# Sliding-window rope: the half-swap of query and key rows moved from the tensor engine to ScalarE row-block copies

A Trainium2 kernel in raw Bass, reviewed for correctness before it was run.

## The reference

~~~python
import jax, jax.numpy as jnp
from jax import lax
import numpy as np
D_MODEL = 1024
BATCH = 1
SEQ = 512
DEPTH = 2
MLA_HEADS = 8
MLA_Q_LORA = 256
MLA_KV_LORA = 128
MLA_NOPE = 64
MLA_ROPE = 32
MLA_V = 64
SWA_HEADS = 8
SWA_KV_HEADS = 2
SWA_HEAD_DIM = 64
SWA_WINDOW = 128
SB_HEADS = 8
SB_HEAD_DIM = 64
D_FF = 4 * D_MODEL
BLOCK = 128
ROPE_THETA = 10000.0
EPS = 1e-6
N_BRANCHES = 3
MIX_A = MLA_HEADS * MLA_V
MIX_B = SWA_HEADS * SWA_HEAD_DIM
MIX_C = SB_HEADS * SB_HEAD_DIM
SPLIT_SIZES = (
    MLA_Q_LORA, MLA_KV_LORA, MLA_ROPE,
    SWA_HEADS * SWA_HEAD_DIM, SWA_KV_HEADS * SWA_HEAD_DIM, SWA_KV_HEADS * SWA_HEAD_DIM,
    SB_HEADS * SB_HEAD_DIM, SB_HEADS * SB_HEAD_DIM, SB_HEADS * SB_HEAD_DIM,
    N_BRANCHES * D_MODEL,
)
IN_WIDTH = sum(SPLIT_SIZES)
SPLIT_POINTS = [int(v) for v in np.cumsum(SPLIT_SIZES)[:-1]]
kernel_name = "hybrid_mla_swa_sinks_stickbreak_gated"
def rms_norm(x, g):
    xf = x.astype(jnp.float32)
    y = xf * lax.rsqrt(jnp.mean(xf * xf, axis=-1, keepdims=True) + EPS)
    return (y * g.astype(jnp.float32)).astype(x.dtype)
def rope(x, positions):
    d = x.shape[-1]
    inv = 1.0 / (ROPE_THETA ** (jnp.arange(0, d, 2, dtype=jnp.float32) / d))
    ang = positions.astype(jnp.float32)[..., None] * inv
    cos = jnp.cos(ang)[:, :, None, :]
    sin = jnp.sin(ang)[:, :, None, :]
    xf = x.astype(jnp.float32)
    x1, x2 = xf[..., : d // 2], xf[..., d // 2:]
    return jnp.concatenate([x1 * cos - x2 * sin, x2 * cos + x1 * sin], axis=-1).astype(x.dtype)
def to_blocks(t):
    b, s = t.shape[:2]
    return jnp.moveaxis(t.reshape(b, s // BLOCK, BLOCK, *t.shape[2:]), 1, 0)
def from_blocks(t):
    t = jnp.moveaxis(t, 0, 1)
    return t.reshape(t.shape[0], t.shape[1] * t.shape[2], *t.shape[3:])
def mla_branch(c_q, c_kv, k_rope, positions, g_q_lat, g_kv_lat, w_uq, w_ukv):
    B, S, _ = c_q.shape
    q = (rms_norm(c_q, g_q_lat) @ w_uq).reshape(B, S, MLA_HEADS, MLA_NOPE + MLA_ROPE)
    q_nope = q[..., :MLA_NOPE]
    q_pe = rope(q[..., MLA_NOPE:], positions)
    kv = (rms_norm(c_kv, g_kv_lat) @ w_ukv).reshape(B, S, MLA_HEADS, MLA_NOPE + MLA_V)
    k_nope, v = kv[..., :MLA_NOPE], kv[..., MLA_NOPE:]
    k_pe = rope(k_rope[:, :, None, :], positions)[:, :, 0]
    scale = (MLA_NOPE + MLA_ROPE) ** -0.5
    key_pos = jnp.arange(S)
    def block(args):
        qn, qp, i = args
        s = (jnp.einsum('bqhd,bkhd->bhqk', qn, k_nope, preferred_element_type=jnp.float32)
             + jnp.einsum('bqhd,bkd->bhqk', qp, k_pe, preferred_element_type=jnp.float32)) * scale
        q_pos = i * BLOCK + jnp.arange(BLOCK)
        s = jnp.where(key_pos[None, :] <= q_pos[:, None], s, -jnp.inf)
        p = jax.nn.softmax(s, axis=-1).astype(v.dtype)
        return jnp.einsum('bhqk,bkhd->bqhd', p, v)
    out = lax.map(block, (to_blocks(q_nope), to_blocks(q_pe), jnp.arange(S // BLOCK)))
    return from_blocks(out).reshape(B, S, MIX_A)
def swa_branch(q, k, v, positions, sinks):
    B, S, _ = q.shape
    G = SWA_HEADS // SWA_KV_HEADS
    n = S // BLOCK
    q = rope(q.reshape(B, S, SWA_HEADS, SWA_HEAD_DIM), positions)
    k = rope(k.reshape(B, S, SWA_KV_HEADS, SWA_HEAD_DIM), positions)
    v = v.reshape(B, S, SWA_KV_HEADS, SWA_HEAD_DIM)
    qb = q.reshape(B, n, BLOCK, SWA_KV_HEADS, G, SWA_HEAD_DIM)
    def band(t):
        tb = t.reshape(B, n, BLOCK, *t.shape[2:])
        prev = jnp.pad(tb, ((0, 0), (1, 0), (0, 0), (0, 0), (0, 0)))[:, :-1]
        return jnp.concatenate([prev, tb], axis=2)
    kb, vb = band(k), band(v)
    s = jnp.einsum('bnqkgd,bnskd->bnkgqs', qb, kb, preferred_element_type=jnp.float32) * SWA_HEAD_DIM ** -0.5
    qi = jnp.arange(BLOCK)[:, None] + BLOCK
    si = jnp.arange(2 * BLOCK)[None, :]
    diff = qi - si
    valid = (diff >= 0) & (diff < SWA_WINDOW)
    blk = jnp.arange(n)
    valid = valid[None] & ((blk[:, None, None] > 0) | (si[None] >= BLOCK))
    s = jnp.where(valid[None, :, None, None], s, -jnp.inf)
    sink = sinks.astype(jnp.float32).reshape(SWA_KV_HEADS, G)[None, None, :, :, None, None]
    m = jnp.maximum(jnp.max(s, axis=-1, keepdims=True), sink)
    p = jnp.exp(s - m)
    p = (p / (jnp.sum(p, axis=-1, keepdims=True) + jnp.exp(sink - m))).astype(v.dtype)
    o = jnp.einsum('bnkgqs,bnskd->bnqkgd', p, vb)
    return o.reshape(B, S, MIX_B)
def stick_breaking_branch(q, k, v):
    B, S, _ = q.shape
    q = q.reshape(B, S, SB_HEADS, SB_HEAD_DIM)
    k = k.reshape(B, S, SB_HEADS, SB_HEAD_DIM)
    v = v.reshape(B, S, SB_HEADS, SB_HEAD_DIM)
    scale = SB_HEAD_DIM ** -0.5
    key_pos = jnp.arange(S)
    def block(args):
        qb, i = args
        z = jnp.einsum('bqhd,bkhd->bhqk', qb, k, preferred_element_type=jnp.float32) * scale
        q_pos = i * BLOCK + jnp.arange(BLOCK)
        before = key_pos[None, :] < q_pos[:, None]
        log_1m_beta = jnp.where(before, jax.nn.log_sigmoid(-z), 0.0)
        tail = lax.cumsum(log_1m_beta, axis=3, reverse=True) - log_1m_beta
        a = jnp.where(before, jnp.exp(jax.nn.log_sigmoid(z) + tail), 0.0).astype(v.dtype)
        return jnp.einsum('bhqk,bkhd->bqhd', a, v)
    out = lax.map(block, (to_blocks(q), jnp.arange(S // BLOCK)))
    return from_blocks(out).reshape(B, S, MIX_C)
def hybrid_layer(x, positions, g_mix_pre, w_in, b_gate, g_q_lat, g_kv_lat, w_uq, w_ukv, swa_sinks,
                 w_o_mla, w_o_swa, w_o_sb, w_out, g_mix_post, g_mlp_pre, w_up, w_down, g_mlp_post):
    B, S, D = x.shape
    h = rms_norm(x, g_mix_pre)
    proj = h @ w_in
    (c_q, c_kv, k_rope, q_swa, k_swa, v_swa, q_sb, k_sb, v_sb, gate_logits) = jnp.split(proj, SPLIT_POINTS, axis=-1)
    o_a = mla_branch(c_q, c_kv, k_rope, positions, g_q_lat, g_kv_lat, w_uq, w_ukv) @ w_o_mla
    o_b = swa_branch(q_swa, k_swa, v_swa, positions, swa_sinks) @ w_o_swa
    o_c = stick_breaking_branch(q_sb, k_sb, v_sb) @ w_o_sb
    gates = jax.nn.sigmoid((gate_logits + b_gate).astype(jnp.float32)).astype(x.dtype)
    gates = gates.reshape(B, S, N_BRANCHES, D)
    mixed = gates[:, :, 0] * o_a + gates[:, :, 1] * o_b + gates[:, :, 2] * o_c
    x = x + rms_norm(mixed @ w_out, g_mix_post)
    h = rms_norm(x, g_mlp_pre)
    u = jnp.square(jax.nn.relu(h @ w_up))
    return x + rms_norm(u @ w_down, g_mlp_post)
def setup_inputs(seed: int = 0) -> dict:
    key = jax.random.key(seed)
    ks = jax.random.split(key, 24)
    f32 = jnp.float32
    def dense(k, fan_in, fan_out):
        return jax.random.normal(k, (DEPTH, fan_in, fan_out), f32) * fan_in ** -0.5
    def gain(k, n):
        return 1.0 + 0.05 * jax.random.normal(k, (DEPTH, n), f32)
    x = jax.random.normal(ks[0], (BATCH, SEQ, D_MODEL), f32)
    start = jax.random.randint(ks[1], (BATCH, 1), 0, 1024, dtype=jnp.int32)
    positions = start + jnp.arange(SEQ, dtype=jnp.int32)[None, :]
    return {
        "x": x,
        "positions": positions,
        "g_mix_pre": gain(ks[2], D_MODEL),
        "w_in": dense(ks[3], D_MODEL, IN_WIDTH),
        "b_gate": 0.02 * jax.random.normal(ks[4], (DEPTH, N_BRANCHES * D_MODEL), f32),
        "g_q_lat": gain(ks[5], MLA_Q_LORA),
        "g_kv_lat": gain(ks[6], MLA_KV_LORA),
        "w_uq": dense(ks[7], MLA_Q_LORA, MLA_HEADS * (MLA_NOPE + MLA_ROPE)),
        "w_ukv": dense(ks[8], MLA_KV_LORA, MLA_HEADS * (MLA_NOPE + MLA_V)),
        "swa_sinks": 0.5 * jax.random.normal(ks[9], (DEPTH, SWA_HEADS), f32),
        "w_o_mla": dense(ks[10], MIX_A, D_MODEL),
        "w_o_swa": dense(ks[11], MIX_B, D_MODEL),
        "w_o_sb": dense(ks[12], MIX_C, D_MODEL),
        "w_out": dense(ks[13], D_MODEL, D_MODEL),
        "g_mix_post": gain(ks[14], D_MODEL),
        "g_mlp_pre": gain(ks[15], D_MODEL),
        "w_up": dense(ks[16], D_MODEL, D_FF),
        "w_down": dense(ks[17], D_FF, D_MODEL),
        "g_mlp_post": gain(ks[18], D_MODEL),
    }
def reference(x, positions, g_mix_pre, w_in, b_gate, g_q_lat, g_kv_lat, w_uq, w_ukv, swa_sinks,
              w_o_mla, w_o_swa, w_o_sb, w_out, g_mix_post, g_mlp_pre, w_up, w_down, g_mlp_post):
    for l in range(DEPTH):
        x = hybrid_layer(x, positions, g_mix_pre[l], w_in[l], b_gate[l], g_q_lat[l], g_kv_lat[l],
                         w_uq[l], w_ukv[l], swa_sinks[l], w_o_mla[l], w_o_swa[l], w_o_sb[l], w_out[l],
                         g_mix_post[l], g_mlp_pre[l], w_up[l], w_down[l], g_mlp_post[l])
    return x
_drawn_inputs = setup_inputs
def setup_inputs(seed=0):
    import zlib
    import numpy as np
    out = dict(_drawn_inputs(seed))
    spreads = {}
    factors = {'b_gate': 7.508, 'g_q_lat': 5.988, 'g_kv_lat': 3.084, 'swa_sinks': 7.632}
    for name, (base, spread) in spreads.items():
        noise = np.random.default_rng([zlib.crc32(name.encode()), seed]).standard_normal(out[name].shape)
        drawn = base * np.exp(spread * noise) if base else spread * noise
        out[name] = __import__('jax').numpy.asarray(drawn.astype(out[name].dtype))
    for name, factor in factors.items():
        out[name] = (out[name] * factor).astype(out[name].dtype)
    return out
~~~

## The kernel before

This version passed the check below.

Parts that the change does not touch are left out, as marked.

~~~python
from contextlib import ExitStack
import concourse.bass as bass
import numpy as np
from concourse import mybir
ALU = mybir.AluOpType
ACT = mybir.ActivationFunctionType
F32 = mybir.dt.float32
F32R = mybir.dt.float32r
I32 = mybir.dt.int32
P = 128
DEPTH, D, SEQ = 2, 1024, 512
HEADS, HEAD = 8, 64
ROPE_DIM, Q_LORA, KV_LORA = 32, 256, 128
D_FF = 4096
WINDOW = 128
EPS = 1e-6
THETA = 10000.0
EPS_ROW = EPS * 1024 / 128
KT = D // P
NB = SEQ // P
PAIRS = HEADS // 2
CH = KT * P
GROUPS = D_FF // D
RING = 4
HALF = 5
ALL, HALF_A, HALF_B = slice(0, SEQ), slice(0, SEQ // 2), slice(SEQ // 2, SEQ)
HALVES = (HALF_A, HALF_B)
# ... lines 28 to 67 left out
ORDER = order()
T = {tile: k for k, (tile, _) in enumerate(ORDER)}
TILES = len(T)
C = {}
# ... lines 72 to 74 left out
CHUNKS = len(C)
LAST = [max(T[tile] for tile, chunk in ORDER if chunk and C[chunk] == c) for c in range(CHUNKS)]
SIDE_CHUNKS = [l * CHUNKS + C[name] for l in range(DEPTH) for name in (("latent", 0), ("latent", 1), ("up", 0, 0), ("up", 0, 1))
               if l or name[0] == "up"]
FETCHED = []
# ... lines 80 to 84 left out
IN_RING = [gc for gc in range(DEPTH * CHUNKS) if gc not in SIDE_CHUNKS]
RING_AT = {gc: n for n, gc in enumerate(IN_RING)}
WIDTH = [4 * P if name == ("mla_v",) else (3 - name[1] % 2) * P if name[0] == "mla" else CH for name in C]
OUT_CHUNKS = [C["out", t] for t in range(KT)]
SIDE = [("latent", 2), ("up", 0, 2)]
LAST_HALF = [("out", KT - 1, 1), ("down", GROUPS - 1, KT - 1, 1)]
FIRST = [(0, 1), (1, 2), (2, 4), (4, 8)]
APART = [("mla_k", 0)] + [("mla_v", j) for j in range(NB - 1)]
G = {tile: k for k, tile in enumerate(tile for tile in T if tile not in SIDE + LAST_HALF + APART)}
V_PRE, V_GATE, V_Q, V_KV, V_POST, V_MPRE, V_MPOST, V_SINK = 0, 8, 32, 34, 35, 43, 51, 59
VECS = V_SINK + HEADS
IDENT, SWAP, NEG_TRI, NEG_ONE, ONE, MASK_CAUSAL, MASK_PREV, MASK_STRICT, NEG_PART, TRI01 = range(10)
N_CONST = 10 * P
TRIG = 4 * 4
PI_BELOW = 3.1415925
BIG = 1e30
TWO_PI = float(2 * np.pi)
# ... lines 102 to 109 left out
CAUSAL = [(0, 0, 512, 0, 0), (1, 128, 384, 1, 0), (3, 384, 128, 1, 384), (2, 256, 256, 2, 0)]
BANDED = [(0, 0, 256, 0, 0), (1, 128, 256, 0, 256), (2, 256, 256, 1, 0), (3, 384, 128, 1, 256)]
CAUSAL_COLS, BANDED_COLS = 1280, 896
POST, MPRE, MPOST = range(3)
SQUARES = 2 * KT - HALF
SQUARED_AT = (0, SQUARES, SQUARES + KT)
SUMMED_AT = (0, SQUARES - 2, SQUARES - 2 + KT - 1)
SUM_OF = {(POST, 0): 3, (POST, 1): 4, (MPRE, 0): 5, (MPOST, 0): 6, (MPOST, 1): 7}
SUMS_PRIOR = (0, 5, 6)
# ... lines 119 to 124 left out
def trunk(nc, A_x, A_pos, A_w, A_vec, A_const, A_trig, A_first, out):
    x_spill = nc.dram_tensor("x_spill", (P, KT, SEQ), F32).ap()
    now = [0]
    with ExitStack() as ctx:
# ... lines 129 to 135 left out
        def sem(name):
            return ctx.enter_context(nc.semaphore(name))
# ... lines 138 to 149 left out
        b_less = place("b_less", [P, DEPTH * KT], F32)
        def vec(i, rows=slice(0, P), layer=None):
            col = (now[0] if layer is None else layer) * VECS + i
            return vec_all[rows, col:col + 1]
# ... lines 154 to 206 left out
        cst_f = place("cst_f", [P, N_CONST], F32, r1)
        pos_i = place("pos_i", [P, SEQ], I32, r1 + 16384 + 14336)
        r3 = at[0]
        at[0] += 24576
# ... lines 211 to 218 left out
        bp_lo = place("bp_lo", [P, BANDED_COLS], F32R, r3 + 7168)
        bmx = [place("bmx0", [P, SEQ], F32R, r1 + 16384 + 14336), place("bmx1", [P, SEQ], F32R, r3 + 10752)]
        bmxr = [place(f"bmxr{s}", [P, SEQ], F32R, r3 + 12800 + 2048 * s) for s in range(2)]
        of = place("of", [P, SEQ], F32, r3 + 20480)
        dn = place("dn", [P, SEQ], F32, r3 + 22528)
        sq = place("sq", [P, 2, SEQ], F32, r3)
        acc = place("acc", [P, SEQ], F32, r3 + 4096)
        rs0 = place("rs0", [P, SEQ], F32, r3 + 8192)
        rst = place("rst", [P, SEQ], F32, r3 + 10240)
        rstd = place("rstd", [P, SEQ], F32, r3 + 12288)
        rsq = place("rsq", [P, SEQ], F32, r3 + 14336)
        hf = place("hf", [P, 3, SEQ], F32, r3 + 16384)
        gate = place("gate", [P, 2, SEQ], F32, r3 + 20480)
        relu = place("relu", [P, 2, SEQ], F32, r2 + 32768)
        usq = place("usq", [P, 2, SEQ], F32, r3 + 18432)
        cf = place("cf", [P, 3, SEQ], F32, r1 + 16384)
        ra = place("ra", [P, SEQ], F32, r1 + 16384 + 6144)
        rb = place("rb", [P, SEQ], F32, r1 + 16384 + 8192)
        rp_hi = place("rp_hi", [P, SEQ], F32R, r1 + 16384 + 10240)
        rp_lo = place("rp_lo", [P, SEQ], F32R, r1 + 16384 + 12288)
        tables = [place(f"tt{i}", [P, SEQ], F32, r1 + 16384 + (10240, 12288, 2048)[i]) for i in range(3)]
        cos_r, sin_r = cf[:, 1, :], cf[:, 2, :]
        COS, SIN, QPE = (tab[:, i, :] for i in range(3))
        mqf = place("mqf", [P, SEQ], F32, r1 + 16384 + 14336)
        bank = [ctx.enter_context(nc.psum_tensor(f"bank{i}", [P, SEQ], F32)) for i in range(8)]
        proj, score = bank[0:2], bank[2:5]
        pv_bank, rot_bank, norm_bank = bank[6], bank[7], bank[7]
        side_bank = bank[3]
        band = [[bank[2], bank[3]], [bank[4], bank[5]]]
        stick = [[(bank[2], 0), (bank[3], 0), (bank[4], 0)], [(bank[5], 0), (bank[7], 0), (bank[4], 256)]]
        STICK_COLS = (512, 512, 256)
        vec_loaded, angles_loaded, const_loaded = sem("vec_loaded"), sem("angles_loaded"), sem("const_loaded")
        x_loaded = [sem(f"x_loaded{t}") for t in range(KT)]
        first_loaded = [sem(f"first_loaded{i}") for i in range(len(FIRST))]
        first_hi, first_lo = sem("first_hi"), sem("first_lo")
        ones_set, warmed = sem("ones_set"), sem("array_warmed")
        const_set = sem("const_set")
        angle_set = sem("angle_set")
# ... lines 257 to 284 left out
        scaled_y = signal("scaled_y", 16)
        res = signal("residual", 16)
        rsq_set = signal("rsq_set", 1)
        y_rsq = signal("y_rsq", 8)
        kr_part = signal("kr_part", 1)
        kr_sum = signal("kr_sum", 1)
        kr_hi = signal("kr_hi", 2)
        kr_lo = signal("kr_lo", 2)
        mq_f = signal("mla_q_f", 8)
        mq_h = signal("mla_q_hi", 8)
        mq_l = signal("mla_q_lo", 8)
        mk_h = signal("mla_k_hi", 8)
        mk_l = signal("mla_k_lo", 4)
        mv_h = signal("mla_v_hi", 4)
        mv_l = signal("mla_v_lo", 4)
        mk_free = signal("first_key_out", 1)
        mv_ones = signal("mla_v_ones", 2)
        trig_r = signal("trig_scaled", 2)
        rp_h = signal("rope_in_hi", 5)
        rp_l = signal("rope_in_lo", 5)
        rot = signal("rotated", 5)
        rot_used = signal("rot_used", 5)
        rp_sum = signal("rope_sum", 5)
        rpo_h = signal("rope_out_hi", 5)
        rpo_l = signal("rope_out_lo", 5)
        wv_h = signal("swa_v_hi", 1)
        wv_ones = signal("swa_v_ones", 2)
        sbh = signal("sb_in_hi", 12)
        sbl = signal("sb_in_lo", 8)
        score_full = signal("score_full", 60)
        shared_half = signal("shared_half", 4)
        shift = signal("score_shifted", 40)
        mx_step = signal("max_step", 64)
        mx_all = signal("max_all", 16)
        p_exp = signal("p_exp", 40)
        p_h = signal("p_hi_ready", 24)
        p_l = signal("p_lo_ready", 24)
        pv_full = signal("pv_full", 24)
        pv_free = signal("pv_free", 24)
# ... lines 324 to 410 left out
        with nc.Block() as block:
# ... lines 412 to 444 left out
            def _(pe):
                def three(o, pairs, start=True, last=True, mm=None):
                    n = len(pairs)
                    for i, ((a, al), (b, bl)) in enumerate(pairs):
# ... lines 449 to 593 left out
                def mla_v(j):
                    c, name = C["mla_v",], ("mla_v", j)
                    s, tok = chunk_at(c), slice(j * P, (j + 1) * P)
                    pe.wait_ge(*wlo(c + 1))
                    if j == NB - 1:
                        take_bank(name)
                    three(v_bank(j)[:, :], [((ckn_hi[:, tok], ckn_lo[:, tok]),
                                             (w_hi[:, s, 0:SEQ], w_lo[:, s, 0:SEQ]))]).then_inc(full.sem, 1)
                def mla_scores(h):
                    s = h % 2
                    pe.wait_ge(*mq_l(h + 1))
                    pe.wait_ge(*k_freed(h - s))
                    if h < 2:
                        pe.wait_ge(*kr_lo(h + 1))
                    if h:
                        pe.wait_ge(*p_exp(banks_of(h)))
                    scores(CAUSAL, [(b, 0) for b in score],
                           lambda j: (mk_hi[:, s, j * P:(j + 1) * P], mk_lo[:, s, j * P:(j + 1) * P]),
                           lambda q0, w: (mq_hi[:, s, q0:q0 + w], mq_lo[:, s, q0:q0 + w]))
                def mla_values(h):
                    if h == 0:
                        pe.wait_ge(*mv_l(NB))
                        pe.wait_ge(*mv_ones(2))
                    own = slice(h % 2, h % 2 + 2)
                    values(h, CAUSAL, lambda j: (mv_hi[:, j, h // 2, own, :], mv_lo[:, j, h // 2, own, :]))
                def rotate(n):
                    pe.wait_ge(*rp_l(n + 1))
                    if n:
                        pe.wait_ge(*rot_used(n))
                    pe.matmul(rot_bank[:, :], cst[:, SWAP, :], rp_hi[:, :], start=True, stop=False)
                    pe.matmul(rot_bank[:, :], cst[:, SWAP, :], rp_lo[:, :], start=False, stop=True)\
                      .then_inc(rot.sem, 1)
                def band_scores(t):
                    pe.wait_ge(*rpo_l(t + 2))
                    pe.wait_ge(*p_exp(banks_of(HEADS + 2 * t)))
                    for n, (j, q0, w, b, col) in enumerate(BANDED):
                        for i in range(3):
                            for r in range(2):
                                rows = slice(HEAD * r, HEAD * (r + 1))
                                pe.matmul(band[r][b][:, col:col + w], (wk_lo if i == 2 else wk_hi)[rows, j * P:(j + 1) * P],
                                          (wq_lo if i == 1 else wq_hi)[rows, t, q0:q0 + w], start=col == 0 and i == 0,
                                          stop=i == 2, skip_group_check=True)
                        if n % 2:
                            both = cst[:, MASK_CAUSAL:MASK_PREV + 1, :].rearrange("p a c -> p (a c)")
                            for r in range(2):
                                if b == 0:
                                    mm = add(band[r][0][:, :].rearrange("p (a c) -> p a c", a=2), cst[:, IDENT, :],
                                             both.unsqueeze(1).broadcast_to([P, 2, 2 * P]))
                                else:
                                    add(band[r][1][:, 0:2 * P], cst[:, IDENT, :], both)
                                    mm = add(band[r][1][:, 2 * P:3 * P], cst[:, IDENT, :], cst[:, MASK_CAUSAL, :])
                            mm.then_inc(score_full.sem, 2)
                def stick_scores(p):
# ... lines 647 to 651 left out
                    def piece(n, rows_of):
                        j, q0, w, b, col = CAUSAL[n]
                        key, query = slice(j * P, (j + 1) * P), slice(q0, q0 + w)
                        for i in range(3):
                            for r in rows_of:
# ... lines 657 to 711 left out
                pe.matmul(bank[2][:, :], cst[:, ONE, :], cst[:, 0:4, :], start=True, stop=True,
                          skip_group_check=True).then_inc(warmed, 1)
                for now[0] in range(DEPTH):
                    if now[0]:
# ... lines 716 to 729 left out
                    mla_v(NB - 1)
                    mla_q(1)
                    tile(("gate", 0, 2), h_hi, h_lo, None, lambda: mla_shift(0))
                    for h in range(HEADS):
                        if h + 1 < HEADS:
                            mla_scores(h + 1)
                        if h + 2 < HEADS:
                            mla_q(h + 2)
                        if h == HEADS - 1:
                            tile(("swa_q", 0), h_hi, h_lo)
                        mla_values(h)
                        between = (lambda: mla_shift(h + 1)) if h + 1 < HEADS else None
                        if h + 3 < HEADS:
                            tile(("gate", 0, h + 3), h_hi, h_lo, None, between)
                        elif h == HEADS - 3:
                            tile(("swa_k",), h_hi, h_lo, None, between)
                        elif h == HEADS - 2:
                            tile(("swa_vt",), h_hi, h_lo, None, between)
                            rotate(0)
                    turn(("swa_v",), ("swa_vt",), vt_at(None))
                    rotate(1)
                    tile(("swa_q", 1), h_hi, h_lo)
                    band_scores(0)
                    rotate(2)
                    tile(("swa_q", 2), h_hi, h_lo)
                    pe.wait_ge(*freed(("swa_v",)))
                    pe.wait_ge(*wv_ones(2))
                    pe.wait_ge(*o_l(PAIRS))
                    for t in range(PAIRS):
                        n = 2 * t
                        if t:
                            band_values(n - 1)
                        out_tile(0, n)
                        band_shift(n)
                        out_tile(0, n + 1)
                        band_shift(n + 1)
                        if t < 2:
                            rotate(t + 3)
                        if t + 1 < PAIRS:
                            tile((("swa_q", 3), ("stick", 0, 0), ("stick", 0, 1))[t], h_hi, h_lo)
                        band_values(n)
                        if t + 1 < PAIRS:
                            band_scores(t + 1)
                    stick_scores(0)
                    band_values(HEADS - 1)
                    tile(("stick_vt", 0), h_hi, h_lo)
                    for p in range(PAIRS):
                        more = p + 1 < PAIRS
                        if more:
                            tile(("stick", p + 1, 0), h_hi, h_lo)
                            if p == 0:
                                turn(("stick", 0, 2), ("stick_vt", 0), vt_at(0))
                            tile(("stick", p + 1, 1), h_hi, h_lo)
                        else:
                            tile(("gate", 2, 0), h_hi, h_lo)
                            tile(("gate", 2, 1), h_hi, h_lo)
# ... lines 786 to 825 left out
            def _(act):
                LN_EXP = "natural_log_exp_and_others"
# ... lines 828 to 839 left out
                def square(j, t, src, h=0):
# ... lines 841 to 848 left out
                    act.activation(sq[:, e % 2, cols], src[:, cols], ACT.Square).then_inc(squared.sem, 1)
                def guess(n, to, src, bias, scale, square=None):
                    act.activation(to, src, ACT.Ln, bias=bias, scale=scale).then_inc(rs_guess.sem, 1)
                    act.wait_ge(*rs_guess(n + 1))
                    act.activation(to, to, ACT.Exp, scale=-0.5).then_inc(rs_guess.sem, 1)
                    if square is not None:
                        act.wait_ge(*rs_guess(n + 2))
# ... lines 856 to 867 left out
                def soft_out(n):
# ... lines 869 to 880 left out
                    act.wait_ge(*den_inv(2 * n + 1))
                    act.activation(to, to, ACT.Exp, scale=-1.0).then_inc(den_inv.sem, 1)
                def band_hi(n):
                    soft_hi(HEADS + n, bs_f[n % 2][:, :], bp_hi[:, :])
                def sink_exp(n):
# ... lines 886 to 888 left out
                    act.activation(dn[HEAD:P, :], bmxr[n % 2][HEAD:P, :].bitcast(F32), ACT.Exp, scale=-1.0,
                                   bias=vec(V_SINK + head, slice(HEAD, P))).then_inc(sink_e.sem, 1)
                def out_hi(n):
                    b, q = n // 2 // PAIRS, n // 2 % PAIRS
                    act.wait_ge(*pv_free(n + 1))
                    act.activation(o_hi[b][:, q, :], of[:, :], ACT.Copy).then_inc(o_h.sem, 1)
                def soft_exp(n):
                    if n < HEADS:
# ... lines 897 to 901 left out
                    for b, w in enumerate(widths):
                        act.wait_ge(*shift(banks_of(n) + b + 1))
                        act.activation(to[:, b * SEQ:b * SEQ + w], banks[b][:, 0:w], ACT.Exp, scale=scale)\
                           .then_inc(p_exp.sem, 1)
                def soft_hi(n, src, dst):
                    act.wait_ge(*p_exp(banks_of(n + 1)))
                    if n > 0:
                        act.wait_ge(*pv_full(n))
                    act.activation(dst, src, ACT.Copy).then_inc(p_h.sem, 1)
                def mla_q(h):
                    act.wait_ge(*mq_f(h + 1))
                    act.activation(mq_hi[:, h % 2, :], mqf[:, :], ACT.Copy).then_inc(mq_h.sem, 1)
                    if h % 2 == 0:
                        tile_ready(("mla_k", h))
                        for s in range(2):
                            act.activation(mk_hi[0:HEAD, s, :], k_bank(h)[HEAD * s:HEAD * (s + 1), :],
                                           ACT.Copy).then_inc(mk_h.sem, 1)
                    split(C["mla", h] + 2)
                def mla_v(j):
                    tile_ready(("mla_v", j))
                    act.activation(mv_hi[:, j, :, 0:3:2, :],
                                   v_bank(j)[:, :].rearrange("p (q r d) -> p q r d", q=PAIRS, r=2), ACT.Copy)\
                       .then_inc(mv_h.sem, 1)
                def rope(n, name, scale):
                    tile_ready(name)
                    if n:
                        act.wait_ge(*rot(n))
                    act.activation(rp_hi[:, :], tile_bank(name)[:, :], ACT.Copy, scale=scale).then_inc(rp_h.sem, 1)
                def rope_out(n, dst):
                    act.wait_ge(*rp_sum(n + 1))
                    act.activation(dst, ra[:, :], ACT.Copy).then_inc(rpo_h.sem, 1)
                def stick_in(p, i):
                    name = ("stick", p, i)
                    if i < 2:
                        if p:
                            split(C[name] + 2)
                        act.wait_ge(*freed(name))
                        src = tmp[:, :]
                    else:
                        tile_ready(name)
                        act.activation(sb_v[p % 2][:, :, :, 0:HEAD],
                                       tile_bank(name)[:, :].rearrange("p (j r d) -> p j r d", j=NB, r=2), ACT.Copy)\
                           .then_inc(sbh.sem, 1)
                        return
                    act.activation(stick_in_hi(p, i), src, ACT.Copy).then_inc(sbh.sem, 1)
                def stick_ln(h):
                    b = fb[h % 2][:, :]
# ... lines 949 to 954 left out
                def stick_hi(h):
                    act.wait_ge(*z_mask(4 * h + 4))
                    if h > 0:
                        act.wait_ge(*tail_full(3 * h))
                    act.activation(sp_hi[:, :], fb[h % 2][:, :], ACT.Copy).then_inc(sp_h.sem, 1)
                def stick_probs(h):
                    act.wait_ge(*sp_l(h + 1))
# ... lines 962 to 966 left out
                def stick_probs_hi(h):
                    act.wait_ge(*a_exp(3 * h + 3))
                    act.wait_ge(*pv_full(2 * HEADS + h))
                    act.activation(p_hi[:, :], fb[h % 2][:, :], ACT.Copy).then_inc(p_h.sem, 1)
                def stick_part(h):
                    act.wait_ge(*pv_full(2 * HEADS + h + 1))
                    if h > 1:
                        act.wait_ge(*sbo_l(h // 2))
                    act.activation(ra[HEAD * (h % 2):HEAD * (h % 2 + 1), :], pv_bank[0:HEAD, :], ACT.Copy)                       .then_inc(sbo_part.sem, 1)
                def stick_out(p):
                    act.wait_ge(*sbo(2 * p + 2))
                    act.activation(o_hi[0][:, p, :], ra[:, :], ACT.Copy).then_inc(sbo_h.sem, 1)
                def gate_soft(t):
                    to = mix[:, t, :]
                    act.wait_ge(*freed(("gate", 0, t)))
                    act.activation(to, to, ACT.Exp, scale=-1.0, bias=less_b(t)).then_inc(gate_step.sem, 1)
                    act.wait_ge(*gate_step(2 * t + 1))
                    act.activation(to, to, ACT.Ln, bias=1.0).then_inc(gate_step.sem, 1)
                    act.wait_ge(*gate_step(2 * t + 2))
                    act.activation(to, to, ACT.Exp, scale=-1.0).then_inc(mix_gate.sem, 1)
                def gate_sigmoid(b, t, to):
                    act.wait_ge(*freed(("gate", b, t)))
                    return act.activation(to, to, ACT.Sigmoid, bias=vec(V_GATE + b * KT + t))
                def mix_high(t):
                    act.wait_ge(*mix_add(KT + t + 1))
                    act.activation(mix_hi[:, t, :], mix[:, t, :], ACT.Copy).then_inc(mix_h.sem, 1)
                def up(g):
                    for t in range(KT):
# ... lines 995 to 1024 left out
                def first_high(i):
                    act.wait_ge(first_loaded[i], 16)
                    act.activation(first(w_hi, i), first(raw, i), ACT.Copy).then_inc(first_hi, 1)
                now[0] = 0
                for i, (a, b) in enumerate(FIRST):
# ... lines 1030 to 1052 left out
                act.activation(cst[:, :, :], cst_f[:, 0:9 * P].rearrange("p (a c) -> p a c", a=9), ACT.Copy)\
                   .then_inc(const_set, 1)
                act.activation(tri01[:, :], cst_f[:, TRI01 * P:(TRI01 + 1) * P], ACT.Copy).then_inc(const_set, 1)
                table_sin(2, QPE, 2, slice(HEAD, P))
                table_sin(2, tab[:, 3, :], 2, slice(0, HEAD))
                act.preload_act_table_set(LN_EXP)
                for now[0] in range(DEPTH):
# ... lines 1060 to 1076 left out
                    for i, to in enumerate((cqn_hi[:, 0, :], cqn_hi[:, 1, :], ckn_hi[:, :])):
                        act.wait_ge(*hf_set(i + 1))
                        act.activation(to, hf[:, i, :], ACT.Copy).then_inc(lat_h.sem, 1)
                    act.wait_ge(*kr_sum(1))
                    for s in range(2):
                        act.activation(mk_hi[HEAD:P, s, :], ra[HEAD:P, :], ACT.Copy).then_inc(kr_hi.sem, 1)
                    mla_q(0)
                    act.wait_ge(*kr_lo(1))
                    act.activation(mk_lo[HEAD:P, 1, :], mk_lo[HEAD:P, 0, :], ACT.Copy).then_inc(kr_lo.sem, 1)
                    if now[0]:
                        act.wait_ge(spilled, 16 * KT * now[0])
# ... lines 1088 to 1125 left out
                    act.activation(wv_hi[:, :, :, 0:HEAD],
                                   tile_bank(("swa_v",))[:, :].rearrange("p (j v d) -> p j v d", j=NB, v=2),
                                   ACT.Copy).then_inc(wv_h.sem, 1)
                    rope_out(1, wq_hi[:, 0, :])
                    split(C["swa_q", 1] + 2)
# ... lines 1131 to 1287 left out
            def _(dve):
# ... lines 1289 to 1316 left out
                def split(c):
# ... lines 1318 to 1322 left out
                    dve.tensor_tensor(chunk_in(gc, w_lo, side_lo)[:, 0:w], chunk_in(gc, raw, side_raw)[:, 0:w],
                                      chunk_in(gc, w_hi, side_hi)[:, 0:w].bitcast(F32), ALU.subtract).then_inc(wlo.sem, 1)
                def gather(j, t, h=0):
                    e, cols = square_of(j, t, h)
# ... lines 1327 to 1350 left out
                def next_lo(t, n, gain, cols=ALL):
                    dve.wait_ge(*hhi(n))
                    dve.scalar_tensor_tensor(out=h_lo[:, t, cols], in0=x[:, t, cols], scalar=gain,
                                             in1=h_hi[:, t, cols].bitcast(F32), op0=ALU.mult,
                                             op1=ALU.subtract).then_inc(hlo.sem, 2 if cols is ALL else 1)
                def residual(p, h, n0, then):
                    cols, n1, pairs = HALVES[h], n0 + KT // 2 * h, KT // 2
# ... lines 1358 to 1383 left out
                def tile_ready(name):
                    dve.wait_ge(*full(T[name] + 1))
                def scaled(name, to, scale=1.0):
                    tile_ready(name)
                    if scale == 1.0:
# ... lines 1389 to 1393 left out
                def probs_lo(n, src, hi, lo):
                    dve.wait_ge(*p_h(n + 1))
                    dve.tensor_tensor(lo, src, hi.bitcast(F32), ALU.subtract).then_inc(p_l.sem, 1)
                def biggest(n, order, banks, to, floor=None):
                    m = 4 * n
# ... lines 1399 to 1439 left out
                def mla_qk(h):
                    dve.wait_ge(*mq_h(h + 1))
                    dve.tensor_tensor(mq_lo[:, h % 2, :], mqf[:, :], mq_hi[:, h % 2, :].bitcast(F32), ALU.subtract)\
                       .then_inc(mq_l.sem, 1)
                    if h % 2 == 0:
                        keys = k_bank(h)
                        dve.wait_ge(*mk_h(h + 1))
                        dve.tensor_tensor(mk_lo[0:HEAD, 0, :], keys[0:HEAD, :], mk_hi[0:HEAD, 0, :].bitcast(F32),
                                          ALU.subtract).then_inc(mk_l.sem, 1)
                        dve.wait_ge(*mk_h(h + 2))
                        dve.tensor_tensor(mk_lo[0:HEAD, 1, :], keys[HEAD:P, :], mk_hi[0:HEAD, 1, :].bitcast(F32),
                                          ALU.subtract).then_inc(k_freed(h)[0], 1)
                    split(C["mla", h] + 2)
                def mla_v(j):
                    dve.wait_ge(*mv_h((j + 1) % NB + 1))
                    ins = dve.tensor_tensor(mv_lo[:, j, :, 0:3:2, :],
                                            v_bank(j)[:, :].rearrange("p (q r d) -> p q r d", q=PAIRS, r=2),
                                            mv_hi[:, j, :, 0:3:2, :].bitcast(F32), ALU.subtract)
                    ins.then_inc(mv_l.sem, 1)
                    if j == NB - 1:
                        dve.wait_ge(*mv_l(1))
                        dve.sem_inc(free_of(("mla_v", j)), 1)
                def mla_biggest(h):
                    biggest(h, CAUSAL, score, mx)
                def rope_in(n, name, scale):
                    dve.wait_ge(*rp_h(n + 1))
                    if n:
                        dve.wait_ge(*rot(n))
                    if scale == 1.0:
                        dve.tensor_tensor(rp_lo[:, :], tile_bank(name)[:, :], rp_hi[:, :].bitcast(F32), ALU.subtract)\
                           .then_inc(rp_l.sem, 1)
                    else:
                        dve.scalar_tensor_tensor(out=rp_lo[:, :], in0=tile_bank(name)[:, :], scalar=scale,
                                                 in1=rp_hi[:, :].bitcast(F32), op0=ALU.mult, op1=ALU.subtract)\
                           .then_inc(rp_l.sem, 1)
                    if n:
                        dve.wait_ge(*rpo_l(n))
                    dve.scalar_tensor_tensor(out=ra[:, :], in0=tile_bank(name)[:, :], scalar=scale, in1=cos_r,
                                             op0=ALU.mult, op1=ALU.mult).then_inc(free_of(name), 1)
                def rope_turn(n, name, dst, hi):
                    dve.wait_ge(*rot(n + 1))
                    if n:
                        dve.wait_ge(*rp_sum(n))
                    dve.tensor_tensor(rb[:, :], rot_bank[:, :], sin_r, ALU.mult).then_inc(rot_used.sem, 1)
                    dve.wait_ge(*rot_used(n + 1))
                    dve.wait_ge(*freed(name))
                    dve.tensor_tensor(ra[:, :], ra[:, :], rb[:, :], ALU.add).then_inc(rp_sum.sem, 1)
                    dve.wait_ge(*rpo_h(n + 1))
                    dve.tensor_tensor(dst, ra[:, :], hi.bitcast(F32), ALU.subtract).then_inc(rpo_l.sem, 1)
                def band_biggest(n):
                    biggest(HEADS + n, [BANDED[0], BANDED[2], BANDED[1], BANDED[3]], band[n % 2],
                            bmx[n % 2], vec(V_SINK + n // 2 + 4 * (n % 2)))
                def band_den(n):
                    dve.wait_ge(*pv_full(HEADS + n + 1))
                    dve.wait_ge(*sink_e(n + 1))
                    dve.tensor_tensor(dn[HEAD:P, :], pv_bank[HEAD:P, :], dn[HEAD:P, :], ALU.add).then_inc(den.sem, 1)
                def band_lo(n):
                    probs_lo(HEADS + n, bs_f[n % 2][:, :], bp_hi[:, :], bp_lo[:, :])
                def mixed(t):
                    name = ("o", 0, t)
                    tile_ready(name)
                    dve.wait_ge(*mix_gate(t + 1))
# ... lines 1502 to 1507 left out
                def stick_in_low(p, i):
                    dve.wait_ge(*sbh(3 * p + i + 1))
                    dve.tensor_tensor(stick_in_lo(p, i), tmp[:, :], stick_in_hi(p, i).bitcast(F32), ALU.subtract)\
                       .then_inc(sbl.sem, 1)
                def stick_v_low(p):
                    name, v = ("stick", p, 2), sb_v[p % 2]
                    dve.wait_ge(*sbh(3 * p + 3))
                    dve.tensor_tensor(v[:, :, :, HEAD:P], tile_bank(name)[:, :].rearrange("p (j r d) -> p j r d", j=NB, r=2),
                                      v[:, :, :, 0:HEAD].bitcast(F32), ALU.subtract).then_inc(free_of(name), 1)
                def stick_min(h):
                    for b, w in enumerate(STICK_COLS):
# ... lines 1519 to 1563 left out
                def up(g):
                    for t in range(KT):
# ... lines 1566 to 1584 left out
                        dve.tensor_tensor(u_lo[g % 2][:, t, :], usq[:, n % 2, :], u_hi[g % 2][:, t, :].bitcast(F32),
                                          ALU.subtract).then_inc(u_l.sem, 1)
                        if g == 0:
                            gather(MPRE, t)
# ... lines 1589 to 1611 left out
                now[0] = 0
                dve.memset(cst[:, 0:5, :].bitcast(F32), 1.0).then_inc(ones_set, 1)
                dve.wait_ge(vec_loaded, 16)
                for l in range(DEPTH):
# ... lines 1616 to 1646 left out
                for now[0] in range(DEPTH):
# ... lines 1648 to 1672 left out
                    def latent_lo(i, lo, hi):
                        dve.wait_ge(*lat_h(i + 1))
                        dve.tensor_tensor(lo, hf[:, i, :], hi.bitcast(F32), ALU.subtract).then_inc(lat_l.sem, 1)
                    tile_ready(("latent", 3))
                    kr_bank = tile_bank(("latent", 3))
                    dve.tensor_tensor(tmp[:, :], tab[:, 3, :], rstd_x[:, :], ALU.mult).then_inc(kr_part.sem, 1)
                    dve.wait_ge(*kr_part(1))
                    dve.tensor_tensor(rb[:, :], kr_bank[:, :], tmp[:, :], ALU.mult).then_inc(free_of(("latent", 3)), 1)
                    dve.wait_ge(*rs_square(2))
                    newton(1, bank[5][:, :], Q_LORA, rs02[:, 0, :], rst2[:, 0, :], rstd2[:, 0, :])
# ... lines 1683 to 1694 left out
                    dve.wait_ge(*freed(("latent", 3)))
                    dve.tensor_tensor(ra[HEAD:P, :], rb[0:HEAD, :], rb[HEAD:P, :], ALU.add).then_inc(kr_sum.sem, 1)
                    mla_q(0)
                    dve.wait_ge(*kr_hi(1))
                    dve.tensor_tensor(mk_lo[HEAD:P, 0, :], ra[HEAD:P, :], mk_hi[HEAD:P, 0, :].bitcast(F32),
                                      ALU.subtract).then_inc(kr_lo.sem, 1)
                    mla_qk(0)
                    scaled(("gate", 0, 1), mix[:, 1, :])
# ... lines 1703 to 1712 left out
                    for h in range(HEADS):
# ... lines 1714 to 1748 left out
                        if h == HEADS - 3:
                            if now[0] == 0:
                                dve.wait_ge(setup_act, 5)
                            dve.tensor_tensor(cos_r, COS, rstd_x[:, :], ALU.mult).then_inc(trig_r.sem, 1)
                            dve.tensor_tensor(sin_r, SIN, rstd_x[:, :], ALU.mult).then_inc(trig_r.sem, 1)
                        if h == HEADS - 2:
                            scaled(("swa_vt",), vt_at(None))
                            rope_turn(0, ("swa_k",), wk_lo[:, :], wk_hi[:, :])
                    dve.wait_ge(*wv_h(1))
                    dve.tensor_tensor(wv_lo[:, :, :, 0:HEAD],
                                      tile_bank(("swa_v",))[:, :].rearrange("p (j v d) -> p j v d", j=NB, v=2),
                                      wv_hi[:, :, :, 0:HEAD].bitcast(F32), ALU.subtract).then_inc(free_of(("swa_v",)), 1)
                    rope_turn(1, ("swa_q", 0), wq_lo[:, 0, :], wq_hi[:, 0, :])
                    out_lo(HEADS - 1)
# ... lines 1763 to 2038 left out
def kernel(**inputs):
# ... lines 2040 to 2061 left out
    args = [nc.dram_tensor(f"in_{n}", v.shape, _mybir.dt.from_np(v.dtype), kind="ExternalInput").ap()
            for n, v in arrays.items()]
    out = nc.dram_tensor("out_y", (P, KT, SEQ), F32, kind="ExternalOutput").ap()
# ... lines 2065 to 2069 left out
~~~

## The change

The rope of the sliding-window key tile and the four query tiles needs each head's two 32-row halves exchanged. The earlier version split the tile into hi and lo float32r parts and multiplied both by a permutation matrix into PSUM. This version has ScalarE copy the four 32-row blocks of the projection bank crosswise into an fp32 SBUF buffer, `turned_rows`, which VectorE multiplies by the sine table. It removes ten matmuls per layer, the low-part subtraction on VectorE, one buffer and two semaphores.

~~~diff
--- before.py
+++ after.py
@@ -233,10 +233,9 @@
         usq = place("usq", [P, 2, SEQ], F32, r3 + 18432)
         cf = place("cf", [P, 3, SEQ], F32, r1 + 16384)
         ra = place("ra", [P, SEQ], F32, r1 + 16384 + 6144)
         rb = place("rb", [P, SEQ], F32, r1 + 16384 + 8192)
-        rp_hi = place("rp_hi", [P, SEQ], F32R, r1 + 16384 + 10240)
-        rp_lo = place("rp_lo", [P, SEQ], F32R, r1 + 16384 + 12288)
+        turned_rows = place("turned_rows", [P, SEQ], F32, r1 + 16384 + 10240)
         tables = [place(f"tt{i}", [P, SEQ], F32, r1 + 16384 + (10240, 12288, 2048)[i]) for i in range(3)]
         cos_r, sin_r = cf[:, 1, :], cf[:, 2, :]
         COS, SIN, QPE = (tab[:, i, :] for i in range(3))
         mqf = place("mqf", [P, SEQ], F32, r1 + 16384 + 14336)
@@ -299,11 +298,9 @@
         mv_l = signal("mla_v_lo", 4)
         mk_free = signal("first_key_out", 1)
         mv_ones = signal("mla_v_ones", 2)
         trig_r = signal("trig_scaled", 2)
-        rp_h = signal("rope_in_hi", 5)
-        rp_l = signal("rope_in_lo", 5)
-        rot = signal("rotated", 5)
+        rp_turned = signal("rope_rows_turned", 20)
         rot_used = signal("rot_used", 5)
         rp_sum = signal("rope_sum", 5)
         rpo_h = signal("rope_out_hi", 5)
         rpo_l = signal("rope_out_lo", 5)
@@ -615,15 +612,8 @@
                         pe.wait_ge(*mv_l(NB))
                         pe.wait_ge(*mv_ones(2))
                     own = slice(h % 2, h % 2 + 2)
                     values(h, CAUSAL, lambda j: (mv_hi[:, j, h // 2, own, :], mv_lo[:, j, h // 2, own, :]))
-                def rotate(n):
-                    pe.wait_ge(*rp_l(n + 1))
-                    if n:
-                        pe.wait_ge(*rot_used(n))
-                    pe.matmul(rot_bank[:, :], cst[:, SWAP, :], rp_hi[:, :], start=True, stop=False)
-                    pe.matmul(rot_bank[:, :], cst[:, SWAP, :], rp_lo[:, :], start=False, stop=True)\
-                      .then_inc(rot.sem, 1)
                 def band_scores(t):
                     pe.wait_ge(*rpo_l(t + 2))
                     pe.wait_ge(*p_exp(banks_of(HEADS + 2 * t)))
                     for n, (j, q0, w, b, col) in enumerate(BANDED):
@@ -744,14 +734,11 @@
                         elif h == HEADS - 3:
                             tile(("swa_k",), h_hi, h_lo, None, between)
                         elif h == HEADS - 2:
                             tile(("swa_vt",), h_hi, h_lo, None, between)
-                            rotate(0)
                     turn(("swa_v",), ("swa_vt",), vt_at(None))
-                    rotate(1)
                     tile(("swa_q", 1), h_hi, h_lo)
                     band_scores(0)
-                    rotate(2)
                     tile(("swa_q", 2), h_hi, h_lo)
                     pe.wait_ge(*freed(("swa_v",)))
                     pe.wait_ge(*wv_ones(2))
                     pe.wait_ge(*o_l(PAIRS))
@@ -762,10 +749,8 @@
                         out_tile(0, n)
                         band_shift(n)
                         out_tile(0, n + 1)
                         band_shift(n + 1)
-                        if t < 2:
-                            rotate(t + 3)
                         if t + 1 < PAIRS:
                             tile((("swa_q", 3), ("stick", 0, 0), ("stick", 0, 1))[t], h_hi, h_lo)
                         band_values(n)
                         if t + 1 < PAIRS:
@@ -924,10 +909,14 @@
                        .then_inc(mv_h.sem, 1)
                 def rope(n, name, scale):
                     tile_ready(name)
                     if n:
-                        act.wait_ge(*rot(n))
-                    act.activation(rp_hi[:, :], tile_bank(name)[:, :], ACT.Copy, scale=scale).then_inc(rp_h.sem, 1)
+                        act.wait_ge(*rot_used(n))
+                    quarter = HEAD // 2
+                    for g in range(4):
+                        other = slice(quarter * (g ^ 1), quarter * (g ^ 1) + quarter)
+                        act.activation(turned_rows[quarter * g:quarter * (g + 1), :], tile_bank(name)[other, :], ACT.Copy,
+                                       scale=scale).then_inc(rp_turned.sem, 1)
                 def rope_out(n, dst):
                     act.wait_ge(*rp_sum(n + 1))
                     act.activation(dst, ra[:, :], ACT.Copy).then_inc(rpo_h.sem, 1)
                 def stick_in(p, i):
@@ -1461,27 +1450,17 @@
                         dve.sem_inc(free_of(("mla_v", j)), 1)
                 def mla_biggest(h):
                     biggest(h, CAUSAL, score, mx)
                 def rope_in(n, name, scale):
-                    dve.wait_ge(*rp_h(n + 1))
-                    if n:
-                        dve.wait_ge(*rot(n))
-                    if scale == 1.0:
-                        dve.tensor_tensor(rp_lo[:, :], tile_bank(name)[:, :], rp_hi[:, :].bitcast(F32), ALU.subtract)\
-                           .then_inc(rp_l.sem, 1)
-                    else:
-                        dve.scalar_tensor_tensor(out=rp_lo[:, :], in0=tile_bank(name)[:, :], scalar=scale,
-                                                 in1=rp_hi[:, :].bitcast(F32), op0=ALU.mult, op1=ALU.subtract)\
-                           .then_inc(rp_l.sem, 1)
+                    dve.wait_ge(*rp_turned(4 * n + 4))
                     if n:
                         dve.wait_ge(*rpo_l(n))
                     dve.scalar_tensor_tensor(out=ra[:, :], in0=tile_bank(name)[:, :], scalar=scale, in1=cos_r,
                                              op0=ALU.mult, op1=ALU.mult).then_inc(free_of(name), 1)
                 def rope_turn(n, name, dst, hi):
-                    dve.wait_ge(*rot(n + 1))
                     if n:
                         dve.wait_ge(*rp_sum(n))
-                    dve.tensor_tensor(rb[:, :], rot_bank[:, :], sin_r, ALU.mult).then_inc(rot_used.sem, 1)
+                    dve.tensor_tensor(rb[:, :], turned_rows[:, :], sin_r, ALU.mult).then_inc(rot_used.sem, 1)
                     dve.wait_ge(*rot_used(n + 1))
                     dve.wait_ge(*freed(name))
                     dve.tensor_tensor(ra[:, :], ra[:, :], rb[:, :], ALU.add).then_inc(rp_sum.sem, 1)
                     dve.wait_ge(*rpo_h(n + 1))
~~~

## The check

The check is the build for the chip, then a run in the instruction-level simulator with its race detector on. The run must end, and the outputs must be finite and agree with the reference within bounds. The ways it can end:

A. it passes
B. a data race: two accesses to the same memory (SBUF, PSUM or DRAM) that nothing orders, a PSUM bank conflict among them
C. a semaphore race: a wait that different increments can meet, or an increment or clear that is not ordered with a wait and can change what the wait sees
D. deadlock or hang: instructions wait on each other for ever, whether the build finds the cycle, the simulator stops, or the run times out
E. NaN or inf turns up in an output or on the way
F. wrong values: finite, but they differ from the reference by more than the check allows
G. a read of memory that was never written or still holds another tile's data, or an access out of bounds
H. the build refuses the kernel: no space, an operand or instruction that the hardware rules do not allow, or a check of the builder such as low-precision accumulation
I. the chip stops the program with an error

## The review, before the run

**Swap and layout.** With `quarter = 32`, `g ^ 1` sends rows 32–63 to 0–31, 0–31 to 32–63, 96–127 to 64–95 and 64–95 to 96–127. `band_scores` takes each head as `HEAD * r` to `HEAD * (r + 1)`, so this exchanges the halves inside each 64-row head. All four blocks are written, so the full read in `rope_turn` meets no unwritten bytes.

**Sign.** This is the main numeric doubt. Rope needs `-x2*sin` in the first half, and the copies carry no sign. The result is right only if the constant `SWAP` was a plain permutation and `SIN` already holds the sign. Both are built in omitted lines. The MLA key path supports a signed table: `rb` is `kr_bank` times a table, and its two halves are simply added. The name `SWAP` also fits. Signed weight columns on that path remain possible, so this is not proved.

**Scale and precision.** `scale` is applied once on the sine side (ScalarE Copy) and once on the cosine side (`scalar=scale`). The fp32 copy loses nothing against the former hi/lo pair.

**Legality.** Each copy covers 32 partitions and starts at 0, 32, 64 or 96. Moving partitions from PSUM to SBUF on ScalarE already occurs in `mk_hi[0:HEAD, s, :]` from `k_bank(h)[HEAD * s:...]`. Output is fp32 in SBUF.

**`turned_rows`, write to read.** ScalarE increments `rp_turned` four times per rope. Five ropes give 20 per layer, matching `signal("rope_rows_turned", 20)`. `rope_in` waits for `rp_turned(4 * n + 4)`, that is 4, 8, 12, 16, 20. `rope_turn(n)` has no wait on it, but it must follow `rope_in(n)` on VectorE, because it adds into the `ra` written there.

**`turned_rows`, read to rewrite.** `rope(n)` waits for `rot_used(n)`, which the multiply of trip n−1 increments. For `n == 0` in layer 1, the last read reaches the tensor engine through `rp_sum(5)`, `rpo_l(5)` and `band_scores(3)`, long before the next `swa_k`. The buffer sits at `rp_hi`'s address, so its overlap with `tt0` is unchanged.

**Projection bank.** ScalarE reads it four times, then VectorE reads it after the 4n+4 wait, then `free_of(name)` releases it. No two engines read it at once, and the tensor engine still takes it only after the release.

**`ra` and `rb`.** The waits on `rpo_l(n)`, `rp_sum(n)`, `freed(name)` and `rot_used(n+1)` remain. `sin_r` is written at `h == HEADS - 3`. `rope_turn(0)` follows `scaled(("swa_vt",), ...)`, whose tile comes after `mla_shift(7)`, which depends on later VectorE work.

**Order once supplied by `rotate`.**
- Trip 0 formerly followed head 7's scores. `rope_turn(0)` still follows the full `swa_vt`, issued after `mla_scores(7)` and `mla_values(6)`.
- In trip 1, both `rope_out(1)` and `rope_turn(1)` come after the `swa_v` copy, which follows `mla_values(7)`. Reuse of MLA memory by `wq_hi` or `wq_lo` would therefore stay safe.
- Trips 2 to 4 write query slots that the earlier band scores do not read.
- `bank[7]` loses a user, and `rot_used` still exists for any hidden wait.

**Deadlock.** Removing tensor-engine waits cannot close a cycle. The new wait is ScalarE on VectorE: `rope(n)` needs `rope_turn(n-1)` to have begun. Its first multiply precedes the wait on `rpo_h`, so `rope_out(n-1)` may come later on ScalarE. Trip 1 looks clear: `swa_q 0` is a head-7 tile, and `rope_turn(0)` is the end of VectorE's head-6 work. Trip 2 most likely follows `rope_out(1)`, which already needs `rot_used(2)`. Trips 3 and 4 depend on omitted ScalarE and VectorE lists. They would hang only if VectorE waited before `rope_turn(n-1)`, directly or through another engine, for ScalarE work placed after the wait in `rope(n)`.

**Names.** A hidden use of `rp_h`, `rp_l` or `rot` would stop the build. All visible uses are gone.

The place that deserves the least trust is the sign convention shared by `SWAP` and `SIN`, followed by the ScalarE order around `rope(3)`.

A 75%, B 5%, C 1%, D 6%, E 1%, F 8%, G 1%, H 3%, I 0%.

Forecast: A.

## The result

The version passed the check. It also gave the right result on a Trainium2 chip.

## An earlier try

An earlier version of this change failed with a data race:

~~~text
PsumBankConflict: PSUM bank conflict (core 0): DVE READ(bank1) and the earlier Activation READ(bank1) both use PSUM bank 1, partitions 0-31, and nothing orders them: the earlier instruction is Activation instruction #158 and engine DVE is only synchronized with Activation instructions through #152. Two engines may not access one 2048-byte PSUM bank within the same 32-partition quadrant at the same time, reads included and whether or not their bytes overlap (here partitions 0-31 on Activation and 0-127 on DVE): the bank is one single-ported RAM per partition and the hardware does not arbitrate. On trn2 the NEFF runs to completion and NRT reports TRAINIUM_NC_ERROR_TYPE_PSUM_COLLISION (NRT_EXEC_COMPLETED_WITH_ERR, code 1004), a colliding read can return corrupted data and a colliding Activation or DVE write is mostly dropped; measured for every pairing of a PE write, an Activation read or write and a DVE read or write in one block, clean across quadrants and across banks. Order the two with a semaphore wait, or put them on different banks. (neuron-cc's scheduler fences such pairs, in a pass concourse does not run; Tile serializes the accesses to each PSUM bank.)
[cut]
~~~

From that version to this one:

~~~diff
--- before.py
+++ after.py
@@ -294,19 +294,18 @@
         mq_l = signal("mla_q_lo", 8)
         mk_h = signal("mla_k_hi", 8)
         mk_l = signal("mla_k_lo", 4)
         mv_h = signal("mla_v_hi", 4)
         mv_l = signal("mla_v_lo", 4)
         mk_free = signal("first_key_out", 1)
         mv_ones = signal("mla_v_ones", 2)
         trig_r = signal("trig_scaled", 2)
         rp_turned = signal("rope_rows_turned", 20)
-        rp_own = signal("rope_own", 5)
         rot_used = signal("rot_used", 5)
         rp_sum = signal("rope_sum", 5)
         rpo_h = signal("rope_out_hi", 5)
         rpo_l = signal("rope_out_lo", 5)
         wv_h = signal("swa_v_hi", 1)
         wv_ones = signal("swa_v_ones", 2)
         sbh = signal("sb_in_hi", 12)
         sbl = signal("sb_in_lo", 8)
         score_full = signal("score_full", 60)
@@ -1446,26 +1445,23 @@
                                             v_bank(j)[:, :].rearrange("p (q r d) -> p q r d", q=PAIRS, r=2),
                                             mv_hi[:, j, :, 0:3:2, :].bitcast(F32), ALU.subtract)
                     ins.then_inc(mv_l.sem, 1)
                     if j == NB - 1:
                         dve.wait_ge(*mv_l(1))
                         dve.sem_inc(free_of(("mla_v", j)), 1)
                 def mla_biggest(h):
                     biggest(h, CAUSAL, score, mx)
                 def rope_in(n, name, scale):
-                    tile_ready(name)
+                    dve.wait_ge(*rp_turned(4 * n + 4))
                     if n:
                         dve.wait_ge(*rpo_l(n))
                     dve.scalar_tensor_tensor(out=ra[:, :], in0=tile_bank(name)[:, :], scalar=scale, in1=cos_r,
-                                             op0=ALU.mult, op1=ALU.mult).then_inc(rp_own.sem, 1)
-                    dve.wait_ge(*rp_own(n + 1))
-                    dve.wait_ge(*rp_turned(4 * n + 4))
-                    dve.sem_inc(free_of(name), 1)
+                                             op0=ALU.mult, op1=ALU.mult).then_inc(free_of(name), 1)
                 def rope_turn(n, name, dst, hi):
                     if n:
                         dve.wait_ge(*rp_sum(n))
                     dve.tensor_tensor(rb[:, :], turned_rows[:, :], sin_r, ALU.mult).then_inc(rot_used.sem, 1)
                     dve.wait_ge(*rot_used(n + 1))
                     dve.wait_ge(*freed(name))
                     dve.tensor_tensor(ra[:, :], ra[:, :], rb[:, :], ALU.add).then_inc(rp_sum.sem, 1)
                     dve.wait_ge(*rpo_h(n + 1))
                     dve.tensor_tensor(dst, ra[:, :], hi.bitcast(F32), ALU.subtract).then_inc(rpo_l.sem, 1)
~~~

## Why

**One bank, two readers.** ScalarE makes four copies from `tile_bank(name)`, one per 32-row block, and VectorE reads the same bank over all 128 partitions in `rope_in`. The Trainium skill's PSUM page says that two engines on one bank and 32-partition quadrant collide even when both only read. What separates them is the first line of `rope_in`, `dve.wait_ge(*rp_turned(4 * n + 4))`.

The earlier try decides this point. Its `rope_in` began with `tile_ready(name)`, which says only that the matmul is done. It read the bank and waited for `rp_turned(4 * n + 4)` afterwards, before releasing the bank. That protected the release and left the two reads unordered. The tool reported "DVE READ(bank1) and the earlier Activation READ(bank1)", with partitions 0-31 on Activation and 0-127 on DVE. Among the four copies, `g = 1` reads rows 0 to 31, because `g ^ 1` is 0. The report does not name the trip. The step to the passing version touches only `rope_in` and the `rp_own` signal it used.

**The count.** Each trip adds four, so trip n needs 4n + 4: 4, 8, 12, 16 and 20, the 20 declared in `signal("rope_rows_turned", 20)`. ScalarE runs the copies in order, one trip after another, so the count stands at 4n until the first copy of trip n finishes. Only the fourth of them can meet the wait. A wait for 4n + 3 would not cover the last copy, and nothing else in `rope_in`, nor in `rope_turn` before its multiply, would order that copy with VectorE's reads of the bank and of `turned_rows` (not run).

**One wait, three jobs.** The same wait orders the writes of `turned_rows` before the multiply in `rope_turn`, which has no wait of its own on `rp_turned`. That holds because `rope_in(n)` comes first on VectorE; `rope_turn` adds into the `ra` written there. It also lets the multiply by `cos_r` carry `.then_inc(free_of(name), 1)` directly: when that instruction ends, ScalarE's four reads have ended too. The earlier try needed `rp_own` and a separate `sem_inc` for this.

**Reuse of `turned_rows`.** `act.wait_ge(*rot_used(n))` holds the next copies until the multiply that reads the buffer is done. Without it, nothing in `rope` would keep ScalarE from overwriting rows still being read (not run). Trip 0 of the second layer has no such wait. There the order runs through `rp_sum(5)`, `rpo_l(5)` and `band_scores(3)`, well before the next `swa_k` tile.

**`ra` and `rb`.** VectorE's reads of its own results still wait on semaphores: `freed(name)` for `ra` and `rot_used(n + 1)` for `rb`. `rp_sum(n)` guards the overwrite of `rb`, and `rpo_l(n)` that of `ra`.

**Values.** The index `g ^ 1` exchanges 0–31 with 32–63 and 64–95 with 96–127, the two halves inside each 64-row head. The copies add no sign. Since the outputs agree with the reference, `sin_r` must already carry the minus for the first half. `scale` is applied once in the Copy and once as `scalar=scale`, so both products carry it once.

**Not settled.** The lines that build `SWAP` and the sine table are left out, so the sign follows from the result and not from code. The ScalarE and VectorE call lists for trips 2 to 4 are left out as well; that they close no cycle follows from the run ending. It is not shown whether the earlier try had further conflicts. No timing is shown, so any gain in speed is open.

## On a chip

The version also gave the right result on a Trainium2 chip, which supports the half-swap copies and the bank ordering beyond the simulator; this rests on the stated chip result. That result alone would be weaker evidence for the ordering: the Trainium skill's PSUM page describes a collision as two accesses at the same time, so an unordered pair that happens not to overlap in a run can still give right values.

## The review in hindsight

The forecast of A was right. The deciding step is in the projection-bank paragraph: "ScalarE reads it four times, then VectorE reads it after the 4n+4 wait, then `free_of(name)` releases it. No two engines read it at once". Together with the listed waits of 4, 8, 12, 16 and 20, this checks exactly the place where the earlier try failed.

The review also noticed that `rope_turn` has no wait on `rp_turned` and closed that through the order of `rope_in` before it.

The weighting can be questioned, though the doubts it named were fair ones. The bank that two engines read got a short paragraph near the middle, and the least trust went to the sign shared by `SWAP` and `SIN` and to the order around `rope(3)`. The sign could not be read from the lines shown, and the review said so. The shared bank read was a hazard that the code could settle, and the review settled it; it hung on a single wait placed before a single read. The review did not say what happens if that wait moves below the read, which is what the earlier try had.

## What to carry to other kernels

When work moves from the tensor engine to ScalarE, so that ScalarE and VectorE both read one PSUM bank in the same 32-partition quadrant, order the two reads against each other; waiting for the matmul and guarding the bank's release is not enough. Check that the wait stands before the second engine's read, and that its count covers the last of the first engine's instructions in that trip. If it does, and no other instruction still uses the bank, the increment on the second reader's completion can also serve as the release of the bank.
